# A change to a kernel

A Trainium2 kernel in Tile for eight cores. Each change is traced through the code before it is run; then its result is given, and at the end why.

## The inputs

From the reference program:

~~~python
D_MODEL = 2048
BATCH = 1
SEQ = 256
DEPTH = 2
GRID_W = 64
CTX_LEN = 256
HEAD_DIM = 128
H_A = 4
WIN_H = 8
WIN_W = 16
H_B = 8
KV_B = 2
H_C = 4
DC = HEAD_DIM // 2
Q_BLOCK = 128
ROPE_THETA = 10000.0
EPS = 1e-6
A_W = H_A * HEAD_DIM
B_QW = H_B * HEAD_DIM
B_KW = KV_B * HEAD_DIM
C_W = H_C * HEAD_DIM
GATE_W = 3 * D_MODEL
SPLITS = (A_W, A_W, A_W, A_W, B_QW, B_KW, B_KW, B_QW, C_W, C_W, C_W, C_W, GATE_W)
N_IN = sum(SPLITS)
kernel_name = "hybrid_natten_gqa_diffattn_prefix_dit"
_drawn_inputs = setup_float32
def setup_float32(seed: int = 0) -> dict:
    key = jax.random.key(0)
    ks = jax.random.split(key, 24)
    f32 = jnp.float32
    sd = D_MODEL ** -0.5
    def nrm(k, shape, s):
        return jax.random.normal(k, shape, f32) * s
    return {
        "x": nrm(ks[0], (BATCH, SEQ, D_MODEL), 1.0),
        "c": nrm(ks[1], (BATCH, D_MODEL), 1.0),
        "ctx": nrm(ks[2], (BATCH, CTX_LEN, D_MODEL), 1.0),
        "c_ctx": nrm(ks[3], (D_MODEL,), 1.0),
        "norm_w": 1.0 + nrm(ks[4], (DEPTH, D_MODEL), 0.02),
        "w_ada": nrm(ks[5], (DEPTH, D_MODEL, 3 * D_MODEL), 0.5 * sd),
        "b_ada": nrm(ks[6], (DEPTH, 3 * D_MODEL), 0.01),
        "w_in": nrm(ks[7], (DEPTH, D_MODEL, N_IN), sd),
        "b_gate": nrm(ks[8], (DEPTH, GATE_W), 0.01),
        "rpb": nrm(ks[9], (DEPTH, H_A, 2 * WIN_H - 1, 2 * WIN_W - 1), 0.02),
        "q_norm_w": 1.0 + nrm(ks[10], (DEPTH, HEAD_DIM), 0.02),
        "k_norm_w": 1.0 + nrm(ks[11], (DEPTH, HEAD_DIM), 0.02),
        "lam_q1": nrm(ks[12], (DEPTH, DC), 0.1),
        "lam_k1": nrm(ks[13], (DEPTH, DC), 0.1),
        "lam_q2": nrm(ks[14], (DEPTH, DC), 0.1),
        "lam_k2": nrm(ks[15], (DEPTH, DC), 0.1),
        "subln_w": 1.0 + nrm(ks[16], (DEPTH, HEAD_DIM), 0.02),
        "w_bo_a": nrm(ks[17], (DEPTH, A_W, D_MODEL), A_W ** -0.5),
        "w_bo_b": nrm(ks[18], (DEPTH, B_QW, D_MODEL), B_QW ** -0.5),
        "w_bo_c": nrm(ks[19], (DEPTH, C_W, D_MODEL), C_W ** -0.5),
        "w_out": nrm(ks[20], (DEPTH, D_MODEL, D_MODEL), sd),
        "final_norm_w": 1.0 + nrm(ks[21], (D_MODEL,), 0.02),
    }
def setup_float32(seed=0):
    import zlib
    import numpy as np
    out = dict(_drawn_inputs(seed))
    spreads = {}
    factors = {'norm_w': 8.0,
     'b_ada': 8.0,
     'b_gate': 8.0,
     'rpb': 8.0,
     'q_norm_w': 8.0,
     'k_norm_w': 8.0,
     'lam_q1': 7.184,
     'lam_k1': 5.605,
     'lam_q2': 6.353,
     'lam_k2': 8.0,
     'subln_w': 8.0,
     'final_norm_w': 2.763}
    for name, (base, spread) in spreads.items():
        noise = np.random.default_rng([zlib.crc32(name.encode()), seed]).standard_normal(out[name].shape)
        drawn = base * np.exp(spread * noise) if base else spread * noise
        out[name] = __import__('jax').numpy.asarray(drawn.astype(out[name].dtype))
    for name, factor in factors.items():
        out[name] = (out[name] * factor).astype(out[name].dtype)
    return out
def setup_inputs():
    return {k: jnp.asarray(v).astype(jnp.bfloat16) for k, v in setup_float32(0).items()}
~~~

## The kernel

This version passes the check below.

~~~python
import math
import numpy as np
import concourse.bass as bass
import concourse.tile as tile
from concourse import mybir
BF = mybir.dt.bfloat16
F16 = mybir.dt.float16
F32 = mybir.dt.float32
I32 = mybir.dt.int32
AF = mybir.ActivationFunctionType
OP = mybir.AluOpType
AX = mybir.AxisListType
GROUP = [list(range(8))]
EPS = 1e-6
ENGINES = [mybir.EngineType.PE, mybir.EngineType.SP, mybir.EngineType.Activation, mybir.EngineType.DVE, mybir.EngineType.Pool]
def input_shard_spec():
    return {}
def _tables():
    pos = np.arange(256)
    row, col = (pos // 64).astype(np.float32), (pos % 64).astype(np.float32)
    def angles(rot):
        n = rot // 4
        inv = (10000.0 ** (-np.arange(n, dtype=np.float32) / n)).astype(np.float32)
        return np.concatenate([row[:, None] * inv, col[:, None] * inv], -1)
    ab, ac = angles(128), angles(64)
    cos_b = np.concatenate([np.cos(ab)] * 2, -1)
    sin_b = np.concatenate([-np.sin(ab), np.sin(ab)], -1)
    cos_c = np.concatenate([np.cos(ac)] * 4, -1)
    sin_c = np.concatenate([-np.sin(ac), np.sin(ac)] * 2, -1)
    t = np.zeros((8, 128, 4, 2, 128), np.float32)
    s = np.zeros((8, 128, 8), np.float32)
    m = np.zeros((8, 128, 256), np.float32)
    c = np.arange(64)
    st = np.clip(c - 8, 0, 48)
    inwin = (c[None] >= st[:, None]) & (c[None] < st[:, None] + 16)
    wmask = np.where(inwin, 0.0, -1e30).astype(np.float32)
    wmask = np.tile(wmask, (2, 4))
    for p in range(8):
        is_c = p >= 4
        tabs = [cos_c if is_c else np.ones_like(cos_c), sin_c if is_c else np.zeros_like(sin_c), cos_b, sin_b]
        for i, a in enumerate(tabs):
            t[p, :, i] = a.reshape(2, 128, 128).transpose(1, 0, 2)
        lo = np.arange(128) < 64
        if is_c:
            s[p, :, 0] = np.where(lo, 64 ** -0.5, 0)
            s[p, :, 1] = np.where(lo, 0, 64 ** -0.5)
        else:
            s[p, :, 0] = 128 ** -0.5
            s[p, :, 1] = 128 ** -0.5
            m[p] = wmask
        s[p, :, 2] = 1.0 if is_c else 0.0
        s[p, :, 3] = 0.0 if is_c else 1.0
    return t.reshape(8, 128, 1024), s, m
def kernel(tc, ins, outs):
    from contextlib import ExitStack
    with ExitStack() as es:
        es.enter_context(tc.manual_schedule(engines=set(ENGINES)))
        _body(tc, ins, outs, es)
def _body(tc, ins, outs, es):
    import ml_dtypes
    nc = tc.nc
    out = outs[0]
    V, S, G, T, SP = nc.vector, nc.scalar, nc.gpsimd, nc.tensor, nc.sync
    pid = SP.partition_id()
    grp = SP.snap(pid // 4)
    hd = SP.snap(pid % 4)
    tabs_np, sc_np, mask_np = _tables()
    d_tab = nc.inline_tensor(tabs_np, name="c_tab")
    d_sc = nc.inline_tensor(sc_np, name="c_sc")
    d_mask = nc.inline_tensor(mask_np.astype(ml_dtypes.bfloat16), name="c_mask")
    cp = es.enter_context(tc.sbuf_pool(name="cp", bufs=1))
    wp = es.enter_context(tc.sbuf_pool(name="wp", bufs=1))
    ap_ = es.enter_context(tc.sbuf_pool(name="act", bufs=1))
    tp = es.enter_context(tc.sbuf_pool(name="tmp", bufs=2))
    pacc = es.enter_context(tc.psum_pool(name="pacc", bufs=4))
    ptr = es.enter_context(tc.psum_pool(name="ptr", bufs=2))
    psc = es.enter_context(tc.psum_pool(name="psc", bufs=2))
    def acc(n=512):
        return pacc.tile([128, n], F32, tag="acc", name="acc")
    def ptile(dt=F32, n=512):
        return ptr.tile([128, n], dt, tag="tr", name="tr")
    def after(inst, dep, why):
        tc.add_manual_dep(inst.ins, dep.ins.name, mybir.DependencyInfo(
            mybir.DependencyClass.Sync, mybir.DependencyReason.DATA), reason=why)
    chain = []
    IN_FLIGHT = 3.4
    def wdma(dst, src, paced=True, dep=None):
        n = 1
        for d in src.shape:
            n *= d
        cost = max(0.36, n * 2 / 333e3 * (2 if src.shape[-1] < 256 else 1))
        i = SP.dma_start(out=dst, in_=src)
        if dep is not None:
            after(i, dep, "order")
        if paced:
            tot = 0.0
            for prev, c in reversed(chain):
                if tot >= IN_FLIGHT:
                    after(i, prev, "pace")
                    break
                tot += c
        chain.append((i, cost))
        return i
    w_in, w_ada = ins["w_in"], ins["w_ada"]
    ident_t = cp.tile([128, 128], F32, name="ident")
    ident = ident_t[:]
    V.memset(ident, 1.0)
    ones_f = cp.tile([128, 128], F32, name="ones_f")
    V.memset(ones_f[:], 1.0)
    G.affine_select(out=ident, in_=ident, pattern=[[1, 128]], compare_op=OP.is_equal, fill=0.0, base=0, channel_multiplier=-1)
    warm = cp.tile([128, 1], F32, name="warm")
    rows0 = cp.tile([32, 128], BF, name="rows0")
    SP.dma_start(out=rows0[0:16, :], in_=ins["c"].rearrange("o (k p) -> (o k) p", p=128))
    SP.dma_start(out=rows0[16:32, :], in_=ins["c_ctx"].rearrange("(k p) -> k p", p=128))
    S.activation(warm[:], ones_f[:, 0:1], AF.Tanh)
    ada_w = {}
    def load_ada(l, parts, paced, first=False):
        src = w_ada[l].rearrange("(k p) n -> p k n", p=128)
        for j in parts:
            for h in range(2):
                t = (wp.tile([128, 8, 256], BF, name="ada", tag="wg%d_%d" % (j, h)) if first
                     else ap_.tile([128, 8, 256], BF, name="ada", tag="adas%d" % h))
                wdma(t[:], src[:, 8 * h:8 * h + 8, bass.ds(pid * 256 + 2048 * j, 256)], paced)
                ada_w[l, j, h] = t
    xT = ap_.tile([128, 2, 512], F32, name="xT")
    xown = ap_.tile([128, 4, 256], BF, name="xown", tag="qT0_1")
    for t in range(4):
        srcd = (ins["ctx"] if t < 2 else ins["x"])[0, (t % 2) * 128:(t % 2) * 128 + 128, bass.ds(pid * 256, 256)]
        wdma(xown[:, t, :], srcd, False)
    load_ada(0, (1,), False, first=True)
    rows1 = cp.tile([14, 256], BF, name="rows1")
    own_s = bass.ds(pid * 256, 256)
    SP.dma_start(out=rows1[0:6, :], in_=ins["b_ada"].rearrange("l (j n) -> (l j) n", j=3)[:, own_s])
    SP.dma_start(out=rows1[6:12, :], in_=ins["b_gate"].rearrange("l (j n) -> (l j) n", j=3)[:, own_s])
    SP.dma_start(out=rows1[12:14, :], in_=ins["norm_w"][:, own_s])
    rows2 = cp.tile([2, 128], BF, name="rows2")
    SP.dma_start(out=rows2[:], in_=ins["subln_w"][:, :])
    load_ada(0, (0,), True, first=True)
    identb = cp.tile([128, 128], BF, name="identb")
    identh = cp.tile([128, 128], F16, name="identh")
    V.tensor_copy(identb[:], ident)
    V.tensor_copy(identh[:], ident)
    ones_b = cp.tile([128, 1], BF, name="ones_b")
    V.memset(ones_b[:], 1.0)
    def rsqrt(dst, v, n, between=None):
        yi = tp.tile([128, n], I32, tag="rsq_i%d" % n, name="yi")
        y = tp.tile([128, n], F32, tag="rsq_y%d" % n, name="y")
        t = tp.tile([128, n], F32, tag="rsq_t%d" % n, name="t")
        V.tensor_scalar(yi[:], v.bitcast(I32), 1, None, op0=OP.logical_shift_right)
        V.tensor_scalar(y[:].bitcast(I32), yi[:], -1.0, float(0x5F1FFFF9), op0=OP.mult, op1=OP.add)
        c0 = 0.703952253
        for it, (a, b) in enumerate(((-c0, c0 * 2.38924456), (-0.5, 1.5))):
            V.tensor_tensor(t[:], y[:], y[:], op=OP.mult)
            if between:
                between()
            V.scalar_tensor_tensor(t[:], t[:], a, v, op0=OP.mult, op1=OP.mult)
            if between:
                between()
            V.scalar_tensor_tensor(dst if it else y[:], t[:], b, y[:], op0=OP.add, op1=OP.mult)
    def allgather(dst, src, *, pattern="R p f -> S p R f"):
        with tc.collective(replica_groups=GROUP, shared_outs=[dst], sems=1) as cc:
            (recv,) = cc.sems
            inc = cc.remote_dma_broadcast_einops(dst, src, remote_sem=recv, repeat=pattern)
            cc.wait_inc(recv, inc, acquire=[dst])
    def interleave(filler, steps, ratio=1):
        for _ in steps:
            for _ in range(ratio):
                next(filler, None)
    def drain_gen(g):
        for _ in g:
            pass
    p0 = ptile(BF, 64)
    T.transpose(p0[:, 0:32], rows0[:], identb[0:32, 0:32])
    vec0 = cp.tile([128, 32], F32, name="vec0")
    V.tensor_copy(vec0[:], p0[:, 0:32])
    csilu = cp.tile([128, 32], F32, name="csilu")
    cth = cp.tile([128, 32], F32, name="cth")
    S.activation(cth[:], vec0[:], AF.Tanh, scale=0.5)
    V.scalar_tensor_tensor(csilu[:], cth[:], 1.0, vec0[:], op0=OP.add, op1=OP.mult)
    cvec = cp.tile([128, 16, 4], F16, name="cvec")
    for i in range(2):
        cs = csilu[:, 16 * i:16 * i + 16]
        V.tensor_scalar(cvec[:, :, 2 * i], cs, 0.5, None, op0=OP.mult)
        V.scalar_tensor_tensor(cvec[:, :, 2 * i + 1], cs, 0.5, cvec[:, :, 2 * i], op0=OP.mult, op1=OP.subtract)
    ada_out = {}
    def ada_cols(l, js):
        for j in js:
            pt = ptile(F32, 16)
            for b in range(2):
                for k in range(16):
                    T.matmul(pt[:, 4 * b:4 * b + 4], ada_w[l, j, k // 8][:, k % 8, b * 128:(b + 1) * 128], cvec[:, k, :],
                             start=k == 0, stop=k == 15)
            o = cp.tile([128, 2, 2], F32, name="ada_%d_%d" % (l, j))
            V.tensor_reduce(o[:], pt[:, 0:8].rearrange("p (b i h) -> p b i h", b=2, i=2), axis=AX.X, op=OP.add)
            bia = vec1[:, 0:28].rearrange("p (b n) -> p b n", b=2)[:, :, 3 * l + j:3 * l + j + 1].to_broadcast([128, 2, 2])
            V.tensor_tensor(o[:], o[:], bia, op=OP.add)
            ada_out[l, j] = o
            yield
    def amul(dst, l):
        nw = vec1[:, 0:28].rearrange("p (b n) -> p b n", b=2)[:, :, 12 + l:13 + l].to_broadcast([128, 2, 2])
        return V.scalar_tensor_tensor(dst.rearrange("p (b i) -> p b i", b=2), ada_out[l, 1][:], 1.0, nw,
                                      op0=OP.add, op1=OP.mult)
    ss0 = cp.tile([128, 4], F32, name="ss0")
    sall0 = cp.tile([128, 8, 4], F32, name="sall_0")
    rstd0 = cp.tile([128, 4], F32, name="rstd0")
    rb0 = [ap_.tile([128, 256], F32, name="rb0_%d" % i, tag="sz%d" % i) for i in range(2)]
    def bcast_cols(cols):
        n = cols.shape[1]
        ps = ptile(F32, 256)
        for i in range(n):
            dgt = tp.tile([128, 128], F32, tag="dgt", name="dgt", bufs=4)
            V.tensor_scalar(dgt[:], ident, cols[:, i:i + 1], None, op0=OP.mult)
            T.matmul(ps[:, i * 128:(i + 1) * 128], ones_f[:], dgt[:], start=True, stop=True)
        return ps
    def own_T():
        for b in range(2):
            pt = ptile(BF, 512)
            for t in range(4):
                T.transpose(pt[:, t * 128:(t + 1) * 128], xown[:, t, b * 128:(b + 1) * 128], identb[:])
            V.tensor_copy(xT[:, b, :], pt[:])
    own_T()
    for t in range(4):
        jk = tp.tile([128, 256], BF, tag="w1k", name="jk", bufs=4)
        S.activation(jk[:], xown[:, t, :], AF.Square, accum_out=ss0[:, t:t + 1])
    allgather(sall0[:], ss0[:])
    tot0 = tp.tile([128, 4], F32, tag="tot", name="tot0")
    V.tensor_reduce(tot0[:], sall0[:].rearrange("p r f -> p f r"), axis=AX.X, op=OP.add)
    V.tensor_scalar(tot0[:], tot0[:], 1.0 / 2048, EPS, op0=OP.mult, op1=OP.add)
    rsqrt(rstd0[:], tot0[:], 4)
    def row0(s):
        V.tensor_copy(rb0[s][:], bcast_cols(rstd0[:, 2 * s:2 * s + 2])[:, 0:256])
    row0(0)
    p1 = ptile(BF, 32)
    for b in range(2):
        T.transpose(p1[:, 14 * b:14 * b + 14], rows1[:, 128 * b:128 * b + 128], identb[0:14, 0:14])
    T.transpose(p1[:, 28:30], rows2[:], identb[0:2, 0:2])
    vec1 = cp.tile([128, 30], F32, name="vec1")
    V.tensor_copy(vec1[:], p1[:, 0:30])
    bgh = cp.tile([128, 2, 6], F32, name="bgh")
    V.tensor_scalar(bgh[:], vec1[:, 0:28].rearrange("p (b n) -> p b n", b=2)[:, :, 6:12], 0.5, None, op0=OP.mult)
    drain_gen(ada_cols(0, (1, 0)))
    a0 = cp.tile([128, 4], F32, name="a0")
    c_done = amul(a0[:], 0)
    w_qkv, w_z, w_g, w_bo, w_o = {}, {}, {}, {}, {}
    NCH = [(0, 2), (2, 4), (4, 8), (8, 12), (12, 16)]
    chunk_of = {k: i for i, (a, b) in enumerate(NCH) for k in range(a, b)}
    def wq(k, a, b):
        i = chunk_of[k]
        return w_qkv[i][:, k - NCH[i][0], a:b]
    def load_qkv(l, chunks, dep=None, parts=(0, 1, 2, 3, 4, 5)):
        src = w_in[l].rearrange("(k p) n -> p k n", p=128)
        base = pid * 128 + grp * 4096
        offs = [base, 2048 + pid * 128, base + 512, 3072 + grp * 128, base + 1024, 3328 + grp * 128]
        for i in chunks:
            a, b = NCH[i]
            if 0 in parts:
                w_qkv[i] = wp.tile([128, b - a, 768], BF, name="wqkv", tag="wqkv%d" % i)
            for g in parts:
                wdma(w_qkv[i][:, :, g * 128:(g + 1) * 128], src[:, a:b, bass.ds(offs[g], 128)], dep=dep)
    def load_z(l):
        src = w_in[l].rearrange("(k p) n -> p k n", p=128)
        for h in range(2):
            w_z[h] = wp.tile([128, 8, 256], BF, name="wz", tag="wz%d" % h)
            for i, o in enumerate([pid * 128 + grp * 4096 + 1536, 3584 + pid * 128]):
                wdma(w_z[h][:, :, i * 128:(i + 1) * 128], src[:, 8 * h:8 * h + 8, bass.ds(o, 128)])
    def load_g(l, js):
        src = w_in[l].rearrange("(k p) n -> p k n", p=128)
        for j in js:
            for h in range(2):
                w_g[j, h] = wp.tile([128, 8, 256], BF, name="wg", tag="wg%d_%d" % (j, h))
                wdma(w_g[j, h][:], src[:, 8 * h:8 * h + 8, bass.ds(6656 + 2048 * j + pid * 256, 256)])
    def load_o(l):
        col = bass.ds(pid * 256, 256)
        def kp(n):
            return ins[n][l].rearrange("(k p) n -> p k n", p=128)[:, :, col]
        for h in range(2):
            w_bo[h] = wp.tile([128, 8, 256], BF, name="wbo", tag="wbo%d" % h)
            w_o[h] = wp.tile([128, 8, 256], BF, name="wo", tag="wo%d" % h)
        wdma(w_bo[0][:, 0:4, :], kp("w_bo_a"))
        wdma(w_bo[0][:, 4:8, :], kp("w_bo_c"))
        wdma(w_bo[1][:], kp("w_bo_b"))
        for h in range(2):
            wdma(w_o[h][:], kp("w_out")[:, 8 * h:8 * h + 8, :])
    QK, VV = (0, 1, 2, 3), (4, 5)
    load_qkv(0, (0, 1), parts=QK)
    h_hi = [ap_.tile([128, 16, 256], F16, name="hhi%d" % s, tag="hhi%d" % s) for s in range(2)]
    h_lo = [ap_.tile([128, 16, 256], F16, name="hlo%d" % s, tag="ex%d" % (2 + s)) for s in range(2)]
    hown = [ap_.tile([128, 2, 2, 256], F16, name="hown%d" % s, tag="tmq%d" % s) for s in range(2)]
    def own_h(s):
        t32 = []
        for b in range(2):
            c_ = 2 * b + 1 - s
            t32.append(tp.tile([128, 256], F32, tag="w1k", name="t32", bufs=4))
            V.scalar_tensor_tensor(t32[b][:], xT[:, b, 256 * s:256 * s + 256], a0[:, c_:c_ + 1], rb0[s][:],
                                   op0=OP.mult, op1=OP.mult)
        sh = [ada_out[0, 0][:, b, 1 - s:2 - s] for b in range(2)]
        for b in range(2):
            S.activation(hown[s][:, 0, b, :], t32[b][:], AF.Identity, bias=sh[b])
        for b in range(2):
            last = V.scalar_tensor_tensor(hown[s][:, 1, b, :], t32[b][:], sh[b], hown[s][:, 0, b, :],
                                          op0=OP.add, op1=OP.subtract)
        dst = [h[s][:].rearrange("p (r b) t -> p r (b t)", b=2) for h in (h_hi, h_lo)]
        with tc.collective(replica_groups=GROUP, shared_outs=dst, sems=2) as cc:
            inc = [cc.remote_dma_broadcast_einops(dst[i], hown[s][:, i].rearrange("p b t -> p (b t)"), remote_sem=cc.sems[i],
                                                  repeat="R p f -> S p R f") for i in range(2)]
            for i in range(2):
                cc.wait_inc(cc.sems[i], inc[i], acquire=[dst[i]])
        return last
    lo_done = own_h(0)
    row0(1)
    load_qkv(0, (2,), dep=lo_done, parts=QK)
    load_qkv(0, (3, 4), parts=QK)
    scl = cp.tile([128, 8], F32, name="scl")
    wdma(scl[:], d_sc[bass.ds(pid, 1), :, :].rearrange("o p n -> (o p) n"))
    m1, m2, f_c, f_a = (scl[:, i:i + 1] for i in range(4))
    qkw = cp.tile([128, 2, 2, 128], BF, name="qkw")
    for i, n in enumerate(("q_norm_w", "k_norm_w")):
        wdma(qkw[:, i], ins[n].rearrange("l d -> (l d)").unsqueeze(0).to_broadcast([128, 256]).rearrange("p (l d) -> p l d", l=2))
    lamt = cp.tile([128, 4, 2, 64], BF, name="lamt")
    for i, n in enumerate(("lam_q1", "lam_k1", "lam_q2", "lam_k2")):
        wdma(lamt[:, i], ins[n].rearrange("l d -> (l d)").unsqueeze(0).to_broadcast([128, 128]).rearrange("p (l d) -> p l d", l=2))
    load_qkv(0, range(5), parts=VV)
    def prep(l, s, pss, tmaj, has_q=True, between=None):
        nq = 2 if has_q else 1
        n = 2 * nq
        srcs = [p.rearrange("p (q h d) -> p q h d", q=nq, h=2) for p in pss]
        ss = tp.tile([128, 4], F32, tag="sqs", name="sqs")
        for tt in range(2):
            for q in range(nq):
                jk = tp.tile([128, 128], BF, tag="sqj", name="sqj")
                S.activation(jk[:], srcs[tt][:, q, 1, :], AF.Square, accum_out=ss[:, tt * nq + q:tt * nq + q + 1])
        v = tp.tile([128, 4], F32, tag="sqv", name="sqv")
        if s == 0:
            for tt in range(2):
                S.copy(tmaj[:, tt, 0:nq, 0, :], srcs[tt][:, :, 0, :])
        else:
            t1 = [tp.tile([128, 2, 2, 128], F32, tag="rt1", name="rt1", bufs=1) for tt in range(1)]
        V.tensor_scalar(v[:, 0:n], ss[:, 0:n], 1.0 / 128, EPS, op0=OP.mult, op1=OP.add)
        rs = tp.tile([128, 4], F32, tag="sqr", name="sqr")
        rsqrt(rs[:, 0:n], v[:, 0:n], n, between)
        for tt in range(2):
            src, dst = srcs[tt], tmaj[:, tt]
            if s == 0:
                for q in range(nq):
                    V.scalar_tensor_tensor(dst[:, q, 1, :], src[:, q, 1, :], rs[:, tt * nq + q:tt * nq + q + 1],
                                           qkw[:, q + 2 - nq, l, :], op0=OP.mult, op1=OP.mult)
                continue
            cs = tab[:, :, tt, :]
            qb = tp.tile([128, 2, 128], F32, tag="w1k", name="qb", bufs=4)
            for q in range(2):
                V.scalar_tensor_tensor(qb[:, q, :], src[:, q, 1, :], rs[:, 2 * tt + q:2 * tt + q + 1], qkw[:, q, l, :],
                                       op0=OP.mult, op1=OP.mult)
            if tt:
                t1 = [tp.tile([128, 2, 2, 128], F32, tag="rt1", name="rt1", bufs=1)]
            t2 = tp.tile([128, 2, 2, 128], F32, tag="rt2", name="rt2", bufs=1)
            t1 = t1[0]
            ca = cs[:, 0, :].unsqueeze(1).to_broadcast([128, 2, 128])
            cb = cs[:, 2, :].unsqueeze(1).to_broadcast([128, 2, 128])
            for a in range(2):
                sb_ = cs[:, 3, 64 * a:64 * a + 64].unsqueeze(1).to_broadcast([128, 2, 64])
                G.tensor_tensor(t2[:, :, 1, 64 * a:64 * a + 64], qb[:, :, 64 * (1 - a):64 * (1 - a) + 64], sb_, op=OP.mult)
            V.tensor_tensor(t1[:, :, 0, :], src[:, :, 0, :], ca, op=OP.mult)
            for a in range(2):
                sc_ = cs[:, 1, :].rearrange("p (m a j) -> p m a j", m=2, a=2)[:, :, a, :]
                for q in range(2):
                    xi = src[:, q, 0, :].rearrange("p (m a j) -> p m a j", m=2, a=2)[:, :, 1 - a, :]
                    xo = t2[:, q, 0, :].rearrange("p (m a j) -> p m a j", m=2, a=2)[:, :, a, :]
                    V.tensor_tensor(xo, xi, sc_, op=OP.mult)
            V.tensor_tensor(t1[:, :, 1, :], qb[:], cb, op=OP.mult)
            V.tensor_tensor(dst, t1[:], t2[:], op=OP.add)
    def heads_T(l, tmaj, qT, kT, ko, has_q=True):
        hl = l == 0
        dt = F32 if hl else F16
        idn = ident if hl else identh[:]
        nq = 2 if has_q else 1
        for q in range(nq):
            isk = q == nq - 1
            for h in range(2):
                pt = ptile(dt, 256)
                for tt in range(2):
                    T.transpose(pt[:, tt * 128:(tt + 1) * 128], tmaj[:, tt, q, h, :], idn)
                if not isk:
                    S.copy(qT[:, h, 0, :], pt[:])
                    if hl:
                        V.tensor_tensor(qT[:, h, 1, :], pt[:], qT[:, h, 0, :], op=OP.subtract)
                else:
                    lst = [(0, m1), (1, m2)] if h == 0 else [(2, 128 ** -0.5)]
                    for i, sc in lst:
                        d = kT[:, i, 0, ko:ko + 256]
                        S.activation(d, pt[:], AF.Copy, scale=sc)
                        if hl:
                            V.scalar_tensor_tensor(kT[:, i, 1, ko:ko + 256], pt[:], sc, d, op0=OP.mult, op1=OP.subtract)
                yield
    def scores(l, s, qt, m, qT, kT, nk):
        ps = psc.tile([128, 512], F32, tag="sc", name="sc")
        h = 0 if m < 2 else 1
        terms = [(0, 0), (1, 0), (0, 1)] if l == 0 else [(0, 0)]
        bia = s == 1 and m == 0
        for i, (a, b) in enumerate(terms):
            T.matmul(ps[:, 0:nk], qT[:, h, a, qt * 128:(qt + 1) * 128], kT[:, m, b, 0:nk],
                     start=i == 0, stop=(i == len(terms) - 1) and not bia)
        if bia:
            T.matmul(ps[:, 256:512], identb[:], bias[l][:, qt, :], start=False, stop=True)
        return ps
    def softmax(ps, nk, tag):
        mx = tp.tile([128, 1], F32, tag="mx", name="mx", bufs=6)
        V.tensor_reduce(mx[:], ps[:, 0:nk], axis=AX.X, op=OP.max, negate=True)
        pe = tp.tile([128, 512], F16, tag="pe" + tag, name="pe")
        sm = tp.tile([128, 1], F32, tag="sm", name="sm", bufs=6)
        S.activation(pe[:, 0:nk], ps[:, 0:nk], AF.Exp, bias=mx[:], accum_out=sm[:])
        return pe, sm
    def recip(sm):
        r = tp.tile([128, 1], F32, tag="rs", name="rs", bufs=6)
        V.reciprocal(r[:], sm[:])
        return r
    def transpose_p(pn, nk, eng):
        pt = ptile(F16, 512)
        for j in range(nk // 128):
            T.transpose(pt[:, j * 128:(j + 1) * 128], pn[:, j * 128:(j + 1) * 128], identh[:])
        o = tp.tile([128, 512], F16, tag="pT", name="pT", bufs=3)
        if eng is S:
            S.copy(o[:, 0:nk], pt[:, 0:nk])
        else:
            V.tensor_copy(o[:, 0:nk], pt[:, 0:nk])
        return o
    def attend(l, s, qt, qT, kT, vt, szt, omine):
        nk = 512 if s else 256
        nj = nk // 128
        qs = slice(qt * 128, (qt + 1) * 128)
        pe1, s1 = softmax(scores(l, s, qt, 0, qT, kT, nk), nk, "1")
        pe2, s2 = softmax(scores(l, s, qt, 1, qT, kT, nk), nk, "2")
        yield
        pe3, s3 = softmax(scores(l, s, qt, 2, qT, kT, nk), nk, "3")
        r1, r2 = recip(s1), recip(s2)
        rl = tp.tile([128, 1], F32, tag="rl", name="rl")
        V.tensor_tensor(rl[:], r2[:], neglam[l][:], op=OP.mult)
        V.tensor_scalar(pe2[:, 0:nk], pe2[:, 0:nk], rl[:], None, op0=OP.mult)
        pa = tp.tile([128, 512], F16, tag="pa", name="pa")
        V.scalar_tensor_tensor(pa[:, 0:nk], pe1[:, 0:nk], r1[:], pe2[:, 0:nk], op0=OP.mult, op1=OP.add)
        yield
        r3 = recip(s3)
        V.tensor_scalar(pe3[:, 0:nk], pe3[:, 0:nk], r3[:], None, op0=OP.mult)
        yield
        pT = transpose_p(pa, nk, S)
        pT3 = transpose_p(pe3, nk, V)
        yield
        yield
        pv = acc(128)
        for j in range(nj):
            T.matmul(pv[:, 0:128], pT[:, j * 128:(j + 1) * 128], vt[j // 2][:, j % 2, 0:128], start=j == 0, stop=j == nj - 1)
        jk = tp.tile([128, 128], BF, tag="sqj", name="sqj")
        st = tp.tile([128, 3], F32, tag="ost", name="ost")
        S.activation(jk[:], pv[:, 0:128], AF.Square, accum_out=st[:, 0:1])
        pvs = tp.tile([128, 128], F32, tag="pvs", name="pvs", bufs=1)
        S.copy(pvs[:], pv[:, 0:128])
        pv3 = acc(128)
        for j in range(nj):
            T.matmul(pv3[:, 0:128], vt[j // 2][:, j % 2, 128:256], pT3[:, j * 128:(j + 1) * 128], start=j == 0, stop=j == nj - 1)
        V.scalar_tensor_tensor(omine[:, 1, qs], pv3[:, 0:128], 0.5, szt[:, 1, qs], op0=OP.mult, op1=OP.mult)
        yield
        V.tensor_scalar(st[:, 1:2], st[:, 0:1], 1.0 / 128, EPS, op0=OP.mult, op1=OP.add)
        rsqrt(st[:, 2:3], st[:, 1:2], 1)
        V.tensor_scalar(st[:, 2:3], st[:, 2:3], f_c, f_a, op0=OP.mult, op1=OP.add)
        on = tp.tile([128, 128], F16, tag="on", name="on")
        V.tensor_scalar(on[:], pvs[:], st[:, 2:3], None, op0=OP.mult)
        yield
        yield
        pt = ptile(F16, 128)
        T.transpose(pt[:], on[:], identh[:])
        V.scalar_tensor_tensor(omine[:, 0, qs], pt[:], subw[l][:], szt[:, 0, qs], op0=OP.mult, op1=OP.mult)
    def both(a, b, lag=3):
        a, b = iter(a), iter(b)
        live = [True, True]
        n = 0
        while any(live):
            for i, g in enumerate((a, b)):
                if live[i] and (i == 0 or n >= lag or not live[0]):
                    try:
                        next(g)
                        yield
                    except StopIteration:
                        live[i] = False
            n += 1
    def silu_z(s, h, szt):
        for b in range(2):
            ps = acc()
            for k in range(16):
                T.matmul(ps[:, 0:256], w_z[k // 8][:, k % 8, b * 128:(b + 1) * 128], h[:, k, :], start=k == 0, stop=k == 15)
                if k % 8 == 7 and k < 15:
                    yield
            th = tp.tile([128, 256], F32, tag="w1k", name="zth", bufs=4)
            S.activation(th[:], ps[:, 0:256], AF.Tanh, scale=0.5)
            V.scalar_tensor_tensor(szt[:, b, :], th[:], 1.0, ps[:, 0:256], op0=OP.add, op1=OP.mult)
            yield
    def gate_blocks(l, todo, tg):
        for j, b, s in todo:
            h = h_hi[s]
            ps = acc()
            for k in range(16):
                T.matmul(ps[:, 0:256], w_g[j, k // 8][:, k % 8, b * 128:(b + 1) * 128], h[:, k, :], start=k == 0, stop=k == 15)
                if k % 8 == 7 and k < 15:
                    yield
            S.activation(tg[s][:, j, b, :], ps[:, 0:256], AF.Tanh, scale=0.5, bias=bgh[:, b, 3 * l + j:3 * l + j + 1])
            yield
    def merge_y(oall, tg, ymine, t0, n):
        for b in range(2):
            tmp = []
            for j, wi, feats in ((0, 0, [(r, 0, r) for r in range(4)]),
                                 (2, 0, [(4 + r, 0, 4 + r) for r in range(4)]),
                                 (1, 1, [(r, 1, r) for r in range(8)])):
                ps = acc()
                for i, (r, which, kk) in enumerate(feats):
                    T.matmul(ps[:, 0:n], w_bo[wi][:, kk, b * 128:(b + 1) * 128], oall[:, r, which, :],
                             start=i == 0, stop=i == len(feats) - 1)
                t = tp.tile([128, 256], F32, tag="w1k", name="ym", bufs=4)
                V.scalar_tensor_tensor(t[:, 0:n], tg[:, j, b, t0:t0 + n], 1.0, ps[:, 0:n], op0=OP.add, op1=OP.mult)
                tmp.append(t)
            V.tensor_tensor(tmp[0][:, 0:n], tmp[0][:, 0:n], tmp[1][:, 0:n], op=OP.add)
            V.tensor_tensor(ymine[:, b, :], tmp[0][:, 0:n], tmp[2][:, 0:n], op=OP.add)
            yield
    def ag3(dst, src):
        allgather(dst.rearrange("p r a t -> p r (a t)"), src.rearrange("p a t -> p (a t)"))
    def qk_ctx_units(l, s, tmj, between=None):
        pq = [acc(), acc()]
        order = [(k, 0) for k in range(4)] + [(k, 1) for k in range(4)]
        order += [(k, i) for k in range(4, 16) for i in range(2)]
        for n, (k, i) in enumerate(order):
            for tt in range(2):
                T.matmul(pq[tt][:], (h_hi, h_lo)[i][s][:, k, tt * 128:(tt + 1) * 128], wq(k, 0, 512),
                         start=n == 0, stop=n == 31)
            if n % 2:
                yield
        prep(l, s, [pq[0][:], pq[1][:]], tmj, between=between)
    def v_units(s, v):
        for tt in range(2):
            pvv = acc(256)
            for k in range(16):
                T.matmul(pvv[:, 0:256], h_hi[s][:, k, tt * 128:(tt + 1) * 128], wq(k, 512, 768), start=k == 0, stop=k == 15)
                if k % 8 == 7 and k < 15:
                    yield
            S.copy(v[:, tt, :], pvv[:, 0:256])
            yield
    kT0 = ap_.tile([128, 3, 2, 512], F16, name="kT0", tag="kT0")
    v0 = [ap_.tile([128, 2, 256], F16, name="v0_%d" % s, tag="v%d" % s) for s in range(2)]
    qT0 = [ap_.tile([128, 2, 2, 256], F16, name="qT0_%d" % s, tag="qT0_%d" % s) for s in range(2)]
    sz = [ap_.tile([128, 2, 256], F32, name="sz%d" % s, tag="sz%d" % s) for s in range(2)]
    tg = [ap_.tile([128, 3, 2, 256], F16, name="tg%d" % s) for s in range(2)]
    omine = [ap_.tile([128, 2, 256], F16, name="omine%d" % s, tag="om%d" % s) for s in range(2)]
    ymine = [ap_.tile([128, 2, 256], F16, name="ymine%d" % s, tag="ym%d" % s) for s in range(2)]
    tmc0 = ap_.tile([128, 2, 2, 2, 128], F32, name="tm0_0", tag="tmq0")
    load_z(0)
    load_ada(0, (2,), True)
    tab = cp.tile([128, 4, 2, 128], F32, name="tab")
    wdma(tab[:], d_tab[bass.ds(pid, 1), :, :].rearrange("o p (i t d) -> p (o i) t d", i=4, t=2))
    wmask = cp.tile([128, 256], BF, name="wmask")
    wdma(wmask[:], d_mask[bass.ds(pid, 1), :, :].rearrange("o p n -> (o p) n"))
    rp_s = nc.dram_tensor("rpb_scratch", [2, 7, 64, 128], BF)
    bias = [cp.tile([128, 2, 256], BF, name="bias%d" % l) for l in range(2)]
    pads = []
    for l in range(2):
        pad = cp.tile([7, 128], BF, name="pad%d" % l)
        V.memset(pad[:], 0.0)
        SP.dma_start(out=pad[:, 48:79], in_=ins["rpb"][l, bass.ds(hd, 1), 4:11, :].rearrange("o r c -> (o r) c"))
        pads.append(pad)
    load_g(0, (0,))
    for l in range(2):
        wdma(rp_s[l], pads[l][:].unsqueeze(1).to_broadcast([7, 64, 128]))
    load_g(0, (1,))
    for l in range(2):
        for qt in range(2):
            for r2 in range(2):
                r = 2 * qt + r2
                base = rp_s[l, 3 - r:7 - r]
                src = bass.AP(tensor=base.tensor, offset=base.offset + 63, ap=[[127, 64], [64 * 128, 4], [1, 64]])
                wdma(bias[l][64 * r2:64 * r2 + 64, qt, :].rearrange("p (j k) -> p j k", j=4), src)
    load_ada(1, (1,), True)
    load_g(0, (2,))
    fw = cp.tile([128, 256], BF, name="fw")
    load_o(0)
    load_ada(1, (0,), True)
    load_ada(1, (2,), True)
    wdma(fw[:], ins["final_norm_w"][bass.ds(pid * 256, 256)].unsqueeze(0).to_broadcast([128, 256]))
    neglam, subw = [], []
    exl = [None, None]
    def lam_a():
        for l in range(2):
            pr = tp.tile([128, 2, 64], F32, tag="lamp", name="lamp", bufs=1)
            V.tensor_tensor(pr[:], lamt[:, 0::2, l, :], lamt[:, 1::2, l, :], op=OP.mult)
            sm = tp.tile([128, 2], F32, tag="lams", name="lams")
            V.tensor_reduce(sm[:], pr[:], axis=AX.X, op=OP.add)
            exl[l] = tp.tile([128, 2], F32, tag="lame", name="lame")
            S.activation(exl[l][:], sm[:], AF.Exp)
    def lam_b():
        for l in range(2):
            neglam.append(cp.tile([128, 1], F32, name="neglam%d" % l))
            subw.append(cp.tile([128, 1], F32, name="subw%d" % l))
        li = [0.8 - 0.6 * math.exp(-0.3 * l) for l in range(2)]
        for l in range(2):
            V.tensor_tensor(neglam[l][:], exl[l][:, 1:2], exl[l][:, 0:1], op=OP.subtract)
        for l in range(2):
            V.tensor_scalar(subw[l][:], vec1[:, 28 + l:29 + l], 0.5 * (1 - li[l]), f_c, op0=OP.mult, op1=OP.mult)
        for l in range(2):
            V.tensor_scalar(neglam[l][:], neglam[l][:], -li[l], f_c, op0=OP.add, op1=OP.mult)
        for l in range(2):
            V.scalar_tensor_tensor(subw[l][:], f_a, 0.5, subw[l][:], op0=OP.mult, op1=OP.add)
    def add_mask():
        for l in range(2):
            for qt in range(2):
                V.scalar_tensor_tensor(bias[l][:, qt, :], bias[l][:, qt, :], f_a, wmask[:], op0=OP.mult, op1=OP.add)
    for u, _ in enumerate(qk_ctx_units(0, 0, tmc0)):
        if u == 12:
            lam_a()
        if u == 14:
            lam_b()
            own_h(1)
    drain_gen(v_units(0, v0[0]))
    ht = heads_T(0, tmc0, qT0[0], kT0, 0)
    for _ in silu_z(0, h_hi[0], sz[0]):
        next(ht, None)
    drain_gen(ht)
    tmx0 = ap_.tile([128, 2, 2, 2, 128], F32, name="tm0_1", tag="tmq1")
    def fill_c():
        ad = [ada_cols(0, (2,)), ada_cols(1, (1,)), ada_cols(1, (0,)), ada_cols(1, (2,))]
        for u, _ in enumerate(qk_ctx_units(0, 1, tmx0)):
            if u in (2, 9, 13):
                drain_gen(ad.pop(0))
            yield
        yield from v_units(1, v0[1])
        add_mask()
        for u, _ in enumerate(silu_z(1, h_hi[1], sz[1])):
            if u == 1:
                drain_gen(ad.pop(0))
            yield
    fc = fill_c()
    interleave(fc, both(attend(0, 0, 0, qT0[0], kT0, v0, sz[0], omine[0]),
                        attend(0, 0, 1, qT0[0], kT0, v0, sz[0], omine[0])))
    oall = [ap_.tile([128, 8, 2, 256], F16, name="oall%d" % s, tag="ex%d" % s) for s in range(2)]
    ag3(oall[0][:], omine[0][:])
    drain_gen(fc)
    load_qkv(1, range(5))
    load_z(1)
    qT0x = ap_.tile([128, 2, 2, 256], F16, name="qT0x", tag="qT0_1")
    yall = [ap_.tile([128, 8, 2, 256], F16, name="yall%d" % s, tag="ex%d" % (2 + s)) for s in range(2)]
    g0 = cp.tile([128, 2, 2], F32, name="g0h")
    V.tensor_scalar(g0[:], ada_out[0, 2][:], 0.5, None, op0=OP.mult)
    a1 = cp.tile([128, 4], F32, name="a1")
    amul(a1[:], 1)
    hmine = [ap_.tile([128, 2, 256], F16, name="hmine%d" % s, tag="hm%d" % s) for s in range(2)]
    smine = [cp.tile([128, 2], F32, name="smine%d" % s) for s in range(2)]
    sall = [cp.tile([128, 8, 2], F32, name="sall%d" % s) for s in range(2)]
    rst = [cp.tile([128, 2], F32, name="rst%d" % s) for s in range(2)]
    def x_steps(l, tmx, qT, kT, v):
        yield from heads_T(l, tmx, qT, kT, 256)
        yield from both(attend(l, 1, 0, qT, kT, v, sz[1], omine[1]),
                        attend(l, 1, 1, qT, kT, v, sz[1], omine[1]))
    def rstd_of(every, rs):
        tot = tp.tile([128, 2], F32, tag="tot", name="tot")
        V.tensor_reduce(tot[:], every[:].rearrange("p r f -> p f r"), axis=AX.X, op=OP.add)
        V.tensor_scalar(tot[:], tot[:], 1.0 / 2048, EPS, op0=OP.mult, op1=OP.add)
        rsqrt(rs[:], tot[:], 2)
    def res_out(s):
        sq = tp.tile([128, 2, 256], BF, tag="w1k", name="sqx", bufs=4)
        for b in range(2):
            ps = acc()
            for k in range(16):
                T.matmul(ps[:, 0:256], w_o[k // 8][:, k % 8, b * 128:(b + 1) * 128], yall[s][:, k // 2, k % 2, :],
                         start=k == 0, stop=k == 15)
                if k == 7:
                    yield
            xs = xT[:, b, 256 * s:256 * s + 256]
            V.scalar_tensor_tensor(xs, ps[:, 0:256], g0[:, b, 1 - s:2 - s], xs, op0=OP.mult, op1=OP.add)
            S.activation(sq[:, b, :], xs, AF.Square)
            yield
        pss = ptile(F32, 16)
        for tt in range(2):
            for b in range(2):
                T.matmul(pss[:, tt:tt + 1], sq[:, b, tt * 128:(tt + 1) * 128], ones_b[:], start=b == 0, stop=b == 1)
        V.tensor_copy(smine[s][:], pss[:, 0:2])
        allgather(sall[s][:], smine[s][:])
    def send_h(s):
        rstd_of(sall[s], rst[s])
        yield
        rb = bcast_cols(rst[s][:])
        for b in range(2):
            hx = tp.tile([128, 256], F32, tag="w1k", name="hx", bufs=4)
            c_ = 2 * b + 1 - s
            V.scalar_tensor_tensor(hx[:], xT[:, b, 256 * s:256 * s + 256], a1[:, c_:c_ + 1], rb[:, 0:256],
                                   op0=OP.mult, op1=OP.mult)
            S.activation(hmine[s][:, b, :], hx[:], AF.Identity, bias=ada_out[1, 0][:, b, 1 - s:2 - s])
        allgather(h_hi[s][:].rearrange("p (r b) t -> p r (b t)", b=2), hmine[s][:].rearrange("p b t -> p (b t)"))
    def fill_x():
        yield from gate_blocks(0, [(j, b, 0) for j in range(3) for b in range(2)], tg)
        yield from merge_y(oall[0], tg[0], ymine[0], 0, 256)
        ag3(yall[0][:], ymine[0][:])
        yield from gate_blocks(0, [(0, b, 1) for b in range(2)], tg)
        yield from res_out(0)
        yield from gate_blocks(0, [(1, 0, 1)], tg)
        yield from send_h(0)
        yield from gate_blocks(0, [(1, 1, 1), (2, 0, 1), (2, 1, 1)], tg)
    fx = fill_x()
    interleave(fx, x_steps(0, tmx0, qT0x, kT0, v0))
    ag3(oall[1][:], omine[1][:])
    drain_gen(fx)
    load_g(1, range(3))
    drain_gen(merge_y(oall[1], tg[1], ymine[1], 0, 256))
    ag3(yall[1][:], ymine[1][:])
    xres = ap_.tile([128, 2, 256], F32, name="xres", tag="qT0_0")
    gb = ap_.tile([128, 256], F32, name="gb")
    kT1 = ap_.tile([128, 3, 1, 512], F16, name="kT1", tag="kT0")
    qT1 = ap_.tile([128, 2, 1, 256], F16, name="qT1", tag="qT0_1")
    v1 = [ap_.tile([128, 2, 256], F16, name="v1_%d" % s, tag="v%d" % s) for s in range(2)]
    tmc = ap_.tile([128, 2, 1, 2, 128], F16, name="tmc", tag="tmq0")
    tmx = ap_.tile([128, 2, 2, 2, 128], F16, name="tmx", tag="tmq1")
    pc = [acc(), acc()]
    def kv_c(tt):
        for k in range(16):
            T.matmul(pc[tt][:], h_hi[0][:, k, tt * 128:(tt + 1) * 128], wq(k, 256, 768), start=k == 0, stop=k == 15)
        S.copy(v1[0][:, tt, :], pc[tt][:, 256:512])
    kv_c(0)
    drain_gen(res_out(1))
    kv_c(1)
    prep(1, 0, [p[:, 0:256] for p in pc], tmc, has_q=False)
    sh1 = send_h(1)
    next(sh1)
    for tt in range(2):
        pt = ptile(F32, 256)
        for b in range(2):
            T.transpose(pt[:, b * 128:(b + 1) * 128], xT[:, b, 256 + tt * 128:256 + tt * 128 + 128], ident)
        V.tensor_copy(xres[:, tt, :], pt[:])
    drain_gen(sh1)
    load_o(1)
    gps = bcast_cols(ada_out[1, 2][:, :, 0])
    V.tensor_scalar(gb[:], gps[:], 0.5, None, op0=OP.mult)
    drain_gen(heads_T(1, tmc, None, kT1, 0, has_q=False))
    pq = [acc(), acc()]
    for k in range(16):
        for tt in range(2):
            T.matmul(pq[tt][:], h_hi[1][:, k, tt * 128:(tt + 1) * 128], wq(k, 0, 512), start=k == 0, stop=k == 15)
    prep(1, 1, [pq[0][:], pq[1][:]], tmx)
    drain_gen(v_units(1, v1[1]))
    def fill1():
        yield from silu_z(1, h_hi[1], sz[1])
        yield from gate_blocks(1, [(j, b, 1) for j in range(3) for b in range(2)], tg)
    f1 = fill1()
    interleave(f1, x_steps(1, tmx, qT1, kT1, v1))
    ag3(oall[1][:], omine[1][:])
    drain_gen(f1)
    yq = [ap_.tile([128, 2, 128], F16, name="yq%d" % i, tag="hm%d" % i) for i in range(2)]
    yaq = [ap_.tile([128, 8, 2, 128], F16, name="yaq%d" % i, tag="ex%d" % (2 + i)) for i in range(2)]
    fall = [ap_.tile([128, 8, 256], F16, name="fall%d" % i, tag="hhi%d" % i) for i in range(2)]
    for i in range(2):
        drain_gen(merge_y(oall[1][:, :, :, i * 128:(i + 1) * 128], tg[1], yq[i], i * 128, 128))
        ag3(yaq[i][:], yq[i][:])
    fin = ap_.tile([128, 2, 256], F16, name="fin", tag="ym0")
    xf = ap_.tile([128, 2, 256], F32, name="xf", tag="sz0")
    fss = cp.tile([128, 2], F32, name="fss")
    fsa = cp.tile([128, 8, 2], F32, name="fsa")
    rsf = cp.tile([128, 2], F32, name="rsf")
    for tt in range(2):
        ps = acc(256)
        for k in range(16):
            T.matmul(ps[:, 0:256], yaq[tt][:, k // 2, k % 2, :], w_o[k // 8][:, k % 8, :], start=k == 0, stop=k == 15)
        V.tensor_tensor(xf[:, tt, :], ps[:, 0:256], gb[:], op=OP.mult)
        V.tensor_tensor(xf[:, tt, :], xf[:, tt, :], xres[:, tt, :], op=OP.add)
        jf = tp.tile([128, 256], F32, name="jf", tag="w1k", bufs=4)
        S.activation(jf[:], xf[:, tt, :], AF.Square, accum_out=fss[:, tt:tt + 1])
        V.tensor_tensor(fin[:, tt, :], xf[:, tt, :], fw[:], op=OP.mult)
        allgather(fall[tt][:], fin[:, tt, :])
    allgather(fsa[:], fss[:])
    rstd_of(fsa, rsf)
    for tt in range(2):
        ot = ap_.tile([128, 8, 256], BF, name="ot%d" % tt, tag="adas%d" % tt)
        V.tensor_scalar(ot[:], fall[tt][:], rsf[:, tt:tt + 1], None, op0=OP.mult)
        SP.dma_start(out=out[0, tt * 128:(tt + 1) * 128, :], in_=ot[:].rearrange("p r n -> p (r n)"))
~~~

## The check

Each version is built for the chip and then run in the instruction-level simulator with its race detector on. The run must end, and the outputs must be finite and agree with the reference within bounds. A version can fail by a data race, a semaphore race, a deadlock, NaN or inf, wrong values, a read of memory that it has not written, or a refusal by the build. The simulator fills memory that was never written with NaN and refuses most reads of bytes that still belong to an earlier tile. Tile gives a tile its slot at its first write; tiles of one tag take their slots in the order in which the code first writes them, while other ready work may be reordered; a deadlock over slots is found when the kernel is built.

## Change 1, to the kernel above

~~~diff
--- before.py
+++ after.py
@@ -520,10 +520,10 @@
             yield
     def ag3(dst, src):
         allgather(dst.rearrange("p r a t -> p r (a t)"), src.rearrange("p a t -> p (a t)"))
-    def qk_ctx_units(l, s, tmj, between=None):
+    def qk_ctx_units(l, s, tmj, head, between=None):
         pq = [acc(), acc()]
-        order = [(k, 0) for k in range(4)] + [(k, 1) for k in range(4)]
-        order += [(k, i) for k in range(4, 16) for i in range(2)]
+        order = [(k, 0) for k in range(head)] + [(k, 1) for k in range(head)]
+        order += [(k, i) for k in range(head, 16) for i in range(2)]
         for n, (k, i) in enumerate(order):
             for tt in range(2):
                 T.matmul(pq[tt][:], (h_hi, h_lo)[i][s][:, k, tt * 128:(tt + 1) * 128], wq(k, 0, 512),
@@ -607,33 +607,35 @@
         for l in range(2):
             for qt in range(2):
                 V.scalar_tensor_tensor(bias[l][:, qt, :], bias[l][:, qt, :], f_a, wmask[:], op0=OP.mult, op1=OP.add)
-    for u, _ in enumerate(qk_ctx_units(0, 0, tmc0)):
+    for u, _ in enumerate(qk_ctx_units(0, 0, tmc0, 4)):
         if u == 12:
             lam_a()
         if u == 14:
             lam_b()
             own_h(1)
     drain_gen(v_units(0, v0[0]))
-    ht = heads_T(0, tmc0, qT0[0], kT0, 0)
-    for _ in silu_z(0, h_hi[0], sz[0]):
-        next(ht, None)
-    drain_gen(ht)
     tmx0 = ap_.tile([128, 2, 2, 2, 128], F32, name="tm0_1", tag="tmq1")
+    ad = [ada_cols(0, (2,)), ada_cols(1, (1,)), ada_cols(1, (0,)), ada_cols(1, (2,))]
     def fill_c():
-        ad = [ada_cols(0, (2,)), ada_cols(1, (1,)), ada_cols(1, (0,)), ada_cols(1, (2,))]
-        for u, _ in enumerate(qk_ctx_units(0, 1, tmx0)):
-            if u in (2, 9, 13):
+        zc = silu_z(0, h_hi[0], sz[0])
+        for u, _ in enumerate(qk_ctx_units(0, 1, tmx0, 8)):
+            yield
+            if u in (5, 6, 7, 8):
+                next(zc)
+                yield
+            if u in (9, 13):
                 drain_gen(ad.pop(0))
-            yield
         yield from v_units(1, v0[1])
         add_mask()
-        for u, _ in enumerate(silu_z(1, h_hi[1], sz[1])):
-            if u == 1:
-                drain_gen(ad.pop(0))
-            yield
+        yield from silu_z(1, h_hi[1], sz[1])
+    def c_steps():
+        yield from heads_T(0, tmc0, qT0[0], kT0, 0)
+        yield from both(attend(0, 0, 0, qT0[0], kT0, v0, sz[0], omine[0]),
+                        attend(0, 0, 1, qT0[0], kT0, v0, sz[0], omine[0]))
     fc = fill_c()
-    interleave(fc, both(attend(0, 0, 0, qT0[0], kT0, v0, sz[0], omine[0]),
-                        attend(0, 0, 1, qT0[0], kT0, v0, sz[0], omine[0])))
+    for _ in range(5):
+        next(fc)
+    interleave(fc, c_steps())
     oall = [ap_.tile([128, 8, 2, 256], F16, name="oall%d" % s, tag="ex%d" % s) for s in range(2)]
     ag3(oall[0][:], omine[0][:])
     drain_gen(fc)
@@ -644,7 +646,6 @@
     g0 = cp.tile([128, 2, 2], F32, name="g0h")
     V.tensor_scalar(g0[:], ada_out[0, 2][:], 0.5, None, op0=OP.mult)
     a1 = cp.tile([128, 4], F32, name="a1")
-    amul(a1[:], 1)
     hmine = [ap_.tile([128, 2, 256], F16, name="hmine%d" % s, tag="hm%d" % s) for s in range(2)]
     smine = [cp.tile([128, 2], F32, name="smine%d" % s) for s in range(2)]
     sall = [cp.tile([128, 8, 2], F32, name="sall%d" % s) for s in range(2)]
@@ -689,7 +690,12 @@
             S.activation(hmine[s][:, b, :], hx[:], AF.Identity, bias=ada_out[1, 0][:, b, 1 - s:2 - s])
         allgather(h_hi[s][:].rearrange("p (r b) t -> p r (b t)", b=2), hmine[s][:].rearrange("p b t -> p (b t)"))
     def fill_x():
-        yield from gate_blocks(0, [(j, b, 0) for j in range(3) for b in range(2)], tg)
+        for u, _ in enumerate(gate_blocks(0, [(j, b, 0) for j in range(3) for b in range(2)], tg)):
+            if u in (3, 9):
+                drain_gen(ad.pop(0))
+            if u == 9:
+                amul(a1[:], 1)
+            yield
         yield from merge_y(oall[0], tg[0], ymine[0], 0, 256)
         ag3(yall[0][:], ymine[0][:])
         yield from gate_blocks(0, [(0, b, 1) for b in range(2)], tg)
~~~

### Trace

1. The diff, hunk by hunk.
 - `qk_ctx_units` takes `head` in place of the constant 4. It touches the two open `acc` accumulators, `h_hi`/`h_lo` and `wqkv`.
 - The ctx call passes 4. The block that ran `silu_z(0, ...)` with `heads_T(0, ...)` is removed. `silu_z(0)` moves into `fill_c` and `heads_T` into `c_steps` (tags `acc`, `tr`, `sz0`, `kT0`, `qT0_0`, `w1k`).
 - `ad` moves up to `_body` scope. `fill_c` pops it at u = 9 and 13, no longer at 2, 9 and 13 and in the x silu.
 - Five units of `fc` run before the interleave.
 - `amul(a1[:], 1)` moves into `fill_x`, with the last two pops of `ad` at u = 3 and 9 (tags `adas0`/`adas1`, `tr`).

2. Does `head=8` still cover each term once? The list is 8 hi entries, 8 lo entries, then 8·2 = 16, so 32 in all. `start=n == 0` and `stop=n == 31` hold. For n = 8 the entry is (0, 1), for n = 16 it is (8, 0), and the last is (15, 1). With head 4 the sum is 4+4+24 = 32. There are 16 yields either way, u = 0..15, and the `prep` call runs on the next resume. The sum is complete.

3. Order of the new interleave. Call F the resumes of `fc`. F1..F5 end at the yields of u = 0..4. `interleave` then runs step k followed by F(k+5).
 - F6 is the yield at u=5, F7 is zc's first `next`, F8 u=6, F9 the second, F10 u=7, F11 the third, F12 u=8, F13 the fourth.
 - F14 is u=9; F15 drains `ada_cols(0,(2,))` and reaches u=10; F18 is u=13; F19 drains (1,1); F20 is u=15; F21 runs `prep` and enters `v_units`.

4. Is `sz[0]` complete after four `next(zc)`? `silu_z` yields at k=7 and after each b, so twice per b and four times in all. The second resume writes `szt[:, 0, :]`; the fourth writes `szt[:, 1, :]` and only then yields. Both halves are therefore written by F13, which lies between steps 8 and 9.

5. Who reads `sz[0]` first? Steps 1 to 4 are `heads_T`. `both` with lag 3 gives a1..a3 at steps 5 to 7, a4 at 8, b1 at 9, a5 at 10, b2 at 11, a6 at 12. The first use of `szt` is `omine[:, 1, qs]`, after the fifth yield of `attend`, hence at step 12. F13 precedes it in code order, so the dependency is a true read after write.

6. Do `scores` read `kT0`/`qT0[0]` too early? `yield from heads_T(...)` runs out before `both` starts. The four (q, h) bodies fill `qT0[0]` and `kT0[..., 0:256]`, and nk = 256 for s = 0. `v0[0]` is drained above, and `neglam`/`subw` come from `lam_b` at u=14 of the ctx pass.

7. Could the `acc` pool (4 banks) lock up? `pq` holds two banks from F1 until `prep` at F21.
 - zc holds one bank across F7..F9 and one across F11..F13, each freed by the Tanh and the multiply emitted right after.
 - a6 at step 12 takes `pv` and `pv3`: 2 + 2 = 4, with zc's readers already emitted ahead.
 - b6 falls at step 18 (b3 13, a7 14, b4 15, a8 16, b5 17), after F22, where `prep` has been emitted; `v_units` then holds one bank.
 Would a strict ring of slots fail here, since a fifth tile would land on `pq`? Before the change a6 was at step 8 and b6 at step 14, when filler unit u = 12 had been reached and `pq` was still open; the fifth `acc` tile was taken there too. A ring would have blocked that version, so slots come from the free ones. Every needed release has its readers earlier in the code.

8. `tr` has two banks. `heads_T` copies its tile out before yielding, and each `ada_cols` is drained whole, with the reduce right behind the matmuls. No `tr` tile stays open over a yield.

9. The `tmp` pool: `pe1`/`pe2`/`pe3` have two buffers for two attends, `pT` three. a's two `pT` tiles are read at a6 (step 12) and b4 allocates at step 15. `pvs`, with one buffer, is read at a7 (step 14) and rewritten at b6 (step 18). `w1k` tiles are consumed where they are made.

10. Deferred ada columns against the SP queue. Tags `adas0`/`adas1` have one slot, in the order (0,2), (1,1), (1,0), (1,2), so `load_ada(1, (2,))` waits for `ada_cols(1,(0,))`, now at `fill_x` u = 3. Does anything ahead of that on TensorE need a DMA queued behind that load? Behind it sit `fw`, `load_qkv(1)` and `load_z(1)`, first used by `kv_c(0)` or later. The gates at `fill_x` u = 0..3 use `w_g[0, ...]`, and those loads sit ahead of it: `load_g(0,(2,))` waits behind `load_ada(1,(1,))`, which needs only `ada_cols(0,(2,))` at F15. `load_o(0)` sits ahead also. No cycle closes.

11. Could a collective stand behind the stalled SP loads? The printed lines do not name the issuing engine. In the earlier version `own_h(1)` was already emitted after `load_ada(1, (2,))`, which waited for a matmul behind the consumption of `h_hi[1]`; that version ran, so the broadcast cannot queue there. `ag3(oall[0])` is first needed by `merge_y`, after u = 11 of the gates, later than both pops in any case.

12. Names and indices. `gate_blocks` with six blocks yields 12 times, u = 0..11, so 3 and 9 occur, each after a finished block. Pops give (1,0) at 3 and (1,2) at 9. `amul(a1[:], 1)` reads `ada_out[1, 1]`, set at F19. `send_h(0)` later in `fill_x` reads `a1` and `ada_out[1, 0]`; `gb` reads `ada_out[1, 2]` after that. `g0` reads `ada_out[0, 2]` after `drain_gen(fc)`, so the pop at u = 9 precedes it.

13. Is a rewritten buffer read late? `silu_z(0)` reads `h_hi[0]` in `fill_c`, well before `send_h(0)` rewrites it; `w_z` is rebound by `load_z(1)` only after `drain_gen(fc)`, so zc and the x silu see layer 0. `sz0` was earlier `rb0[0]`, last read in `own_h(0)`. `add_mask` still precedes every use of `bias`.

14. GpSimd work: `prep(0, 1)` now precedes `ag3(oall[0])` in the code. Its inputs depend only on `pq`, `tab` and `qkw`, none of which needs that gather, and all eight cores run the same order. No new operand is introduced: all instructions are moved ones, and GpSimd still reads SBUF `qb` and `tab`.

15. Weighing: no fault was followed to a failure. The riskiest access is the read of `szt` at step 12, closed by the fourth `next(zc)` at u = 8 (F13). The next riskiest is the one-slot `adas` chain, closed by the pops at `fill_x` u = 3 and 9 in load order. The forecast is a pass.

Verdict before the run: it passes the check (chance of passing: 90 in 100).

### Result

The version passed the check.

## Why change 1 passed

A near version read memory that it had not written, or went out of bounds:

~~~text
concourse.bass_interp.WorkerFailure: Worker process crashed during simulation: 1 (exit code 1), 2 (exit code 1), 4 (exit code 1), 5 (exit code 1), 6 (exit code 1), 7 (exit code 1), 8 (exit code 1)
Worker 1 raised RuntimeError: Attempt to read data for sbuf tensor sz0_380 (id: 67) accessed memory that's uninitialized
(The other workers' errors are in this exception's `raised`, and on stderr.)
~~~

From that version to this one:

~~~diff
--- before.py
+++ after.py
@@ -634,4 +634,6 @@
                         attend(0, 0, 1, qT0[0], kT0, v0, sz[0], omine[0]))
     fc = fill_c()
+    for _ in range(5):
+        next(fc)
     interleave(fc, c_steps())
     oall = [ap_.tile([128, 8, 2, 256], F16, name="oall%d" % s, tag="ex%d" % s) for s in range(2)]
~~~

The easiest break is the first read of `sz[0]`: `omine[:, 1, qs]`, made on the sixth resume of the first `attend`, reads `szt[:, 1, :]`. Four `heads_T` steps precede `both`, so that read is step 12. The half is written by the fourth `next(zc)`, on the thirteenth resume of `fc`.

`interleave` runs a step and then one resume. With `for _ in range(5)` / `next(fc)` ahead of it, sixteen resumes are done before step 12, and the thirteenth falls after step 8. The write is therefore traced first, and the read is ordered behind it.

The near version differs only in lacking those two lines. There step 12 comes after eleven resumes, so the second half of `sz[0]` has no writer yet. The read is traced with nothing to depend on, and the simulator stops with `sz0_380` "uninitialized". The message names the tensor but not the instruction; the `omine[:, 1, qs]` product is the likely one.

The rule, from the code and this message: a tile's reader depends only on writes that the code has already emitted, so host order of generators decides.

On a chip. No chip run of this version is shown, and a pass in the simulator leaves that open.

The trace in hindsight. The forecast was right. Steps 3 to 5 decided it: thirteenth resume against step 12, which recounts. Step 7 has one false count: "`v_units` then holds one bank". After F22 its first tile has been copied out by `S.copy(v[:, tt, :], pvv[:, 0:256])`, so zero are held; the margin is larger and the conclusion stands. The other counts hold. Step 11 rests on inference about the engine that issues the broadcast, which the printed lines do not name, and step 7 on inference from the earlier version about how slots are handed out. The pass settles both doubts for the build and the simulator: no slot cycle over `acc` or `adas`, and no collective stuck behind the loads.

To carry over. When a producer moves into a filler generator, count the filler's resumes up to the write against the consumer's steps up to the first read, including any head start; an interleave that emits the read first leaves it without a writer.
